# A change to a kernel

A Trainium2 kernel in Tile. Each change is traced through the code before it is run; then its result is given, and at the end why.

## The inputs

From the reference program:

~~~python
D_MODEL = 1024
BATCH = 1
SEQ = 512
DEPTH = 1
S5_WIDTH = D_MODEL // 2
S5_GROUP_SIZE = 16
S5_GROUPS = S5_WIDTH // S5_GROUP_SIZE
S5_STATE = 64
S5_DT_MIN = 1e-3
S5_DT_MAX = 1e-1
POOL_WIDTH = D_MODEL // 2
POOL_WINDOWS = (2, 4, 8, 16)
POOL_GROUP_SIZE = POOL_WIDTH // len(POOL_WINDOWS)
ATTN_HEADS = 16
HEAD_DIM = 64
ATTN_WIDTH = ATTN_HEADS * HEAD_DIM
ATTN_PATTERNS = ((128, 1), (512, 4), (2048, 16))
ATTN_BLOCK = 64
N_BRANCHES = 3
IN_WIDTH = S5_WIDTH + POOL_WIDTH + 3 * ATTN_WIDTH + N_BRANCHES * D_MODEL
D_FF = 4 * D_MODEL
NORM_EPS = 1e-6
NEG_INF = -1e30
kernel_name = 'hybrid_s5_pool_dilated_attn_encoder'
_drawn_inputs = setup_inputs
def setup_inputs(seed: int = 0) -> dict:
    key = jax.random.key(seed)
    ks = jax.random.split(key, 24)
    f32 = jnp.float32
    def nrm(k, shape, scale):
        return jax.random.normal(k, shape, f32) * scale
    G, N, P = S5_GROUPS, S5_STATE, S5_GROUP_SIZE
    n_idx = jnp.arange(N, dtype=f32)
    return {
        'x': nrm(ks[0], (BATCH, SEQ, D_MODEL), 1.0),
        'norm_mix': 1.0 + nrm(ks[1], (DEPTH, D_MODEL), 0.02),
        'w_in': nrm(ks[2], (DEPTH, D_MODEL, IN_WIDTH), D_MODEL ** -0.5),
        's5_lam_re': -0.5 + nrm(ks[3], (DEPTH, 2, G, N), 0.01),
        's5_lam_im': math.pi * n_idx + nrm(ks[4], (DEPTH, 2, G, N), 0.01),
        's5_log_dt': jax.random.uniform(ks[5], (DEPTH, 2, G), f32, math.log(S5_DT_MIN), math.log(S5_DT_MAX)),
        's5_b_re': nrm(ks[6], (DEPTH, 2, G, N, P), (2 * P) ** -0.5),
        's5_b_im': nrm(ks[7], (DEPTH, 2, G, N, P), (2 * P) ** -0.5),
        's5_c_re': nrm(ks[8], (DEPTH, 2, G, P, N), N ** -0.5),
        's5_c_im': nrm(ks[9], (DEPTH, 2, G, P, N), N ** -0.5),
        's5_d': nrm(ks[10], (DEPTH, S5_WIDTH), 1.0),
        's5_w_glu': nrm(ks[11], (DEPTH, S5_WIDTH, S5_WIDTH), S5_WIDTH ** -0.5),
        'pool_w': nrm(ks[12], (DEPTH, len(POOL_WINDOWS), POOL_GROUP_SIZE, POOL_GROUP_SIZE), POOL_GROUP_SIZE ** -0.5),
        'pool_scale': 1.0 + nrm(ks[13], (DEPTH, POOL_WIDTH), 0.1),
        'w_branch_s5': nrm(ks[14], (DEPTH, S5_WIDTH, D_MODEL), S5_WIDTH ** -0.5),
        'w_branch_pool': nrm(ks[15], (DEPTH, POOL_WIDTH, D_MODEL), POOL_WIDTH ** -0.5),
        'w_branch_attn': nrm(ks[16], (DEPTH, ATTN_WIDTH, D_MODEL), ATTN_WIDTH ** -0.5),
        'w_out': nrm(ks[17], (DEPTH, D_MODEL, D_MODEL), D_MODEL ** -0.5),
        'norm_mlp': 1.0 + nrm(ks[18], (DEPTH, D_MODEL), 0.02),
        'w_up': nrm(ks[19], (DEPTH, D_MODEL, D_FF), D_MODEL ** -0.5),
        'w_down': nrm(ks[20], (DEPTH, D_FF, D_MODEL), D_FF ** -0.5),
        'norm_final': 1.0 + nrm(ks[21], (D_MODEL,), 0.02),
    }
def setup_inputs(seed=0):
    import zlib
    import numpy as np
    out = dict(_drawn_inputs(seed))
    spreads = {}
    factors = {'norm_mix': 4.517,
     's5_lam_re': 8.0,
     's5_b_re': 3.334,
     's5_b_im': 3.39,
     's5_c_re': 3.368,
     's5_c_im': 3.361,
     'norm_mlp': 3.419,
     'norm_final': 2.757}
    for name, (base, spread) in spreads.items():
        noise = np.random.default_rng([zlib.crc32(name.encode()), seed]).standard_normal(out[name].shape)
        drawn = base * np.exp(spread * noise) if base else spread * noise
        out[name] = jnp.asarray(drawn.astype(out[name].dtype))
    for name, factor in factors.items():
        out[name] = (out[name] * factor).astype(out[name].dtype)
    return out
~~~

## The kernel

This version passes the check below.

~~~python
from contextlib import ExitStack
import numpy as np
import concourse.bass as bass
import concourse.tile as tile
from concourse import mybir
from concourse._compat import with_exitstack
F32 = mybir.dt.float32
F32R = mybir.dt.float32r
I32 = mybir.dt.int32
AF = mybir.ActivationFunctionType
ALU = mybir.AluOpType
PSUM = bass.MemoryType.PSUM
MUL, ADD, SUB = ALU.mult, ALU.add, ALU.subtract
L = 512
D = 1024
H = 16
DFF = 4096
EPS = 1e-6
MAGIC = 12582912.0
LOG2E = 1.4426950408889634
LN2_HI = 0.693359375
LN2_LO = -2.12194440054690583e-4
TWO_PI_A = 6.28125
TWO_PI_B = 0.0019350051879882812
TWO_PI_C = 3.0199157e-07
INV_2PI = 0.15915494309189535
PI = 3.1415925
GELU_C = 0.7978845608028654
NZ = 59
ET = mybir.EngineType
MANUAL = {ET.PE, ET.Pool}
def ap(t, off, dims):
    return bass.AP(t.tensor, t.offset + off, dims)
def part(t):
    return list(t.ap[0])
@with_exitstack
def trunk(ctx: ExitStack, tc: tile.TileContext, a: dict, out, dbg=None):
    nc = tc.nc
    VE, SE, GE, TE, SP = nc.vector, nc.scalar, nc.gpsimd, nc.tensor, nc.sync
    dbg = dbg or {}
    ctx.enter_context(tc.manual_schedule(engines=MANUAL))
    def pool(name, bufs=1, **kw):
        return ctx.enter_context(tc.tile_pool(name=name, bufs=bufs, reuse_waits="tile", **kw))
    def fr(t):
        return t.bitcast(F32)
    def dump(name, t):
        if name in dbg:
            SP.dma_start(out=dbg[name], in_=t)
    const = pool("const")
    gv_p = pool("gv")
    small = pool("small", 8)
    raw_p = pool("raw", 3)
    w_p = pool("w", 2)
    z_p = pool("z", NZ)
    ps_p = pool("ps", 8, space=PSUM)
    def z(dt=F32, n=512):
        t = z_p.tile([128, 512], dt, tag="z", name="z")
        return t if n == 512 else t[:, 0:n]
    def zr():
        return z(F32R)
    def ps():
        return ps_p.tile([128, 512], F32, tag="ps", name="ps")
    def sm(n=1):
        t = small.tile([128, 4], F32, tag="sm", name="sm")
        return t[:, 0:n]
    def raw():
        return raw_p.tile([128, 1024], F32, tag="raw", name="raw")
    def copy(eng, o, i, scale=1.0):
        if eng is SE:
            SE.activation(out=o, in_=i, func=AF.Copy, scale=scale)
        elif scale != 1.0:
            eng.tensor_scalar(out=o, in0=i, scalar1=scale, scalar2=1.0, op0=MUL, op1=MUL)
        else:
            eng.tensor_copy(out=o, in_=i)
    def tt(o, i, j, op, eng=None):
        (eng or VE).tensor_tensor(out=o, in0=i, in1=j, op=op)
    def stt(o, i, s, j, op0, op1):
        VE.scalar_tensor_tensor(out=o, in0=i, scalar=s, in1=j, op0=op0, op1=op1)
    def ts(o, i, s1, s2, op0, op1, eng=None):
        (eng or VE).tensor_scalar(out=o, in0=i, scalar1=s1, scalar2=s2, op0=op0, op1=op1)
    def split(h, l, src, scale=1.0, he=None, le=None):
        copy(he or SE, h, src, scale)
        if scale != 1.0:
            stt(l, src, scale, fr(h), MUL, SUB)
        else:
            tt(l, src, fr(h), SUB, le)
    def mm3(o, wh, wl, xh, xl, first, last):
        TE.matmul(o, wh, xh, start=first, stop=False)
        TE.matmul(o, wh, xl, start=False, stop=False)
        TE.matmul(o, wl, xh, start=False, stop=last)
    pieces = []
    state = {"raw": 0, "split": 0}
    raws, splits = {}, {}
    def add_piece(src, kind="w"):
        pieces.append((src, kind))
        return len(pieces) - 1
    def emit_raw(i):
        src = pieces[i][0]
        A, B = src.shape[1], src.shape[2]
        r = raw()[:, 0:A * B].rearrange("p (a b) -> p a b", a=A)
        SP.dma_start(out=r, in_=src)
        raws[i] = r
    def emit_split(i):
        src, kind = pieces[i]
        A, B = src.shape[1], src.shape[2]
        r = raws.pop(i)
        if kind == "z":
            hs, ls = [], []
            for k in range(A):
                h, l = zr(), zr()
                split(h, l, r[:, k])
                hs.append(h)
                ls.append(l)
            splits[i] = (hs, ls)
            return
        h = w_p.tile([128, 1024], F32R, tag="wh", name="wh")[:, 0:A * B].rearrange("p (a b) -> p a b", a=A)
        l = w_p.tile([128, 1024], F32R, tag="wl", name="wl")[:, 0:A * B].rearrange("p (a b) -> p a b", a=A)
        split(h, l, r)
        splits[i] = ([h[:, k] for k in range(A)], [l[:, k] for k in range(A)])
    def prefetch(i, ahead=1, raw_ahead=3):
        while state["raw"] <= min(i + raw_ahead, len(pieces) - 1):
            emit_raw(state["raw"])
            state["raw"] += 1
        while state["split"] <= min(i + ahead, len(pieces) - 1):
            emit_split(state["split"])
            state["split"] += 1
    def piece(i):
        prefetch(i)
        return splits[i]
    def cols(w, c0, n=128):
        return w[:, c0:c0 + n].rearrange("(k p) f -> p k f", p=128)
    def rows(w, k0, nk, c0, n=512):
        return w[k0 * 128:(k0 + nk) * 128, c0:c0 + n].rearrange("(k p) f -> p k f", p=128)
    w_in, w_out, w_up, w_down = a["w_in"], a["w_out"], a["w_up"], a["w_down"]
    C_POOL, C_Q, C_K, C_V, C_G = 512, 1024, 2048, 3072, 4096
    P_v = [[add_piece(rows(w_in, 2 * i, 2, C_V + 512 * hf), "z" if hf == 0 else "w") for i in range(4)] for hf in range(2)]
    P_s5 = [add_piece(cols(w_in, 128 * j)) for j in range(4)]
    P_qk = []
    for i in range(8):
        P_qk.append((add_piece(cols(w_in, C_K + 128 * i)), add_piece(cols(w_in, C_Q + 128 * i))))
    P_pool = [add_piece(cols(w_in, C_POOL + 128 * j)) for j in range(4)]
    P_c1 = [(add_piece(cols(w_in, C_G + 2048 + 128 * m)), add_piece(cols(a["w_branch_attn"], 128 * m))) for m in range(8)]
    P_c2, P_c3 = [], []
    for lst, off, w in ((P_c2, 1024, a["w_branch_pool"]), (P_c3, 0, a["w_branch_s5"])):
        for m in range(0, 8, 2):
            g0 = add_piece(cols(w_in, C_G + off + 128 * m))
            b = add_piece(cols(w, 128 * m, 256))
            g1 = add_piece(cols(w_in, C_G + off + 128 * (m + 1)))
            lst.append((g0, b, g1))
    P_wo = [[add_piece(rows(w_out, 2 * i, 2, 512 * hf), "w" if hf == 0 else "z") for i in range(4)] for hf in range(2)]
    P_up, P_dn = [], []
    for g in range(4):
        P_up.append([add_piece(cols(w_up, 1024 * g + 128 * m)) for m in range(8)])
        P_dn.append([[add_piece(rows(w_down, 8 * g + 2 * i, 2, 512 * hf), "z" if (g == 3 and hf == 1) else "w")
                      for i in range(4)] for hf in range(2)])
    ident = const.tile([128, 128], F32, name="ident")
    mhalf = const.tile([128, 1], F32, name="mhalf")
    GE.memset(mhalf, -0.5)
    def gvec(name):
        g = gv_p.tile([128, D], F32, tag="g", name="g")
        SP.dma_start(out=g, in_=ap(a[name], 0, [[0, 128], [1, D]]))
        return g
    def rstd(ss):
        ms = sm()
        ts(ms, ss, 1.0 / D, EPS, MUL, ADD, GE)
        rs = sm()
        tt(rs, ms, mhalf, ALU.pow, GE)
        return rs
    def to_feature(src, hT, lT, t):
        for q in range(2):
            p = ps()
            for k in range(4):
                TE.transpose(p[:, k * 128:k * 128 + 128], src[:, (4 * q + k) * 128:(4 * q + k + 1) * 128], ident)
            for k in range(4):
                o = slice(t * 128, t * 128 + 128)
                split(hT[4 * q + k][:, o], lT[4 * q + k][:, o], p[:, k * 128:k * 128 + 128])
    right1 = tc.alloc_tile_pool(name="s5", bufs=1, side="right", reuse_waits="tile")
    prep_p = tc.alloc_tile_pool(name="prep", bufs=1, side="right", reuse_waits="tile")
    XS = right1.tile([128, 64, 2, 2, 16], F32, name="XS")
    Ud = tc.dram_tile([512, 512], F32, name="Ud")
    Fd = tc.dram_tile([2, 8, 4, 2, 512], F32, name="Fd")
    Kd = tc.dram_tile([512, 240], F32, name="Kd")
    xT_h = [zr() for _ in range(8)]
    xT_l = [zr() for _ in range(8)]
    xts = []
    for t in range(4):
        x = w_p.tile([128, 1024], F32, tag=("wh", "wl")[t % 2], name="xt")
        SP.dma_start(out=x, in_=a["x"][t * 128:t * 128 + 128, :])
        xts.append(x)
        if t == 0:
            SP.dma_start(out=ident, in_=a["ident"])
            g_mix = gvec("norm_mix")
        if t < 2:
            prefetch(0, -1, (1, 3)[t] - 1 + (t == 1))
    vt = [[None] * 2 for _ in range(4)]
    def v_evac(t, hf, p):
        vt[t][hf] = z()
        copy(SE, vt[t][hf], p)
    for t in range(4):
        x = xts[t]
        sq = prep_p.tile([128, 1024], F32, tag="sq", name="sq")
        ss = sm()
        SE.activation(out=sq, in_=x, func=AF.Square, accum_out=ss)
        rs = rstd(ss)
        stt(x, x, rs, g_mix, MUL, MUL)
        to_feature(x, xT_h, xT_l, t)
        p = ps()
        o = slice(t * 128, t * 128 + 128)
        for i in range(4):
            hs, ls = piece(P_v[0][i]) if t == 0 else splits[P_v[0][i]]
            for kk in range(2):
                k = 2 * i + kk
                mm3(p, xT_h[k][:, o], xT_l[k][:, o], hs[kk], ls[kk], k == 0, k == 7)
        v_evac(t, 0, p)
    def tokmajor(P, lhs_h, lhs_l, nk_per=2):
        acc = [ps() for _ in range(4)]
        n = len(P) * nk_per
        for i, pi in enumerate(P):
            hs, ls = piece(pi)
            for kk in range(nk_per):
                k = i * nk_per + kk
                for t in range(4):
                    o = slice(t * 128, t * 128 + 128)
                    mm3(acc[t], lhs_h[k][:, o], lhs_l[k][:, o], hs[kk], ls[kk], k == 0, k == n - 1)
        return acc
    acc = tokmajor(P_v[1], xT_h, xT_l)
    for t in range(4):
        v_evac(t, 1, acc[t])
    def s5_prep():
        lre = prep_p.tile([64, 64], F32, name="lre")
        lim = prep_p.tile([64, 64], F32, name="lim")
        ldt = prep_p.tile([64, 1], F32, name="ldt")
        SP.dma_start(out=lre, in_=a["s5_lam_re"])
        SP.dma_start(out=lim, in_=a["s5_lam_im"])
        SP.dma_start(out=ldt, in_=a["s5_log_dt"])
        cnt = [0]
        def tl(n=64):
            cnt[0] += 1
            return prep_p.tile([64, n], F32, name=f"sp{cnt[0]}")
        def neg(o, i):
            ts(o, i, -1.0, 1.0, MUL, MUL)
        def rnd(o, i, mul, add=0.0):
            ts(o, i, mul, add, MUL, ADD)
            ts(o, o, MAGIC, -MAGIC, ADD, ADD)
        def exp_to(o, x, n):
            xc, k, r, p = tl(n), tl(n), tl(n), tl(n)
            ts(xc, x, -87.0, 88.0, ALU.max, ALU.min)
            rnd(k, xc, LOG2E)
            stt(r, k, -LN2_HI, xc, MUL, ADD)
            stt(r, k, -LN2_LO, r, MUL, ADD)
            ts(p, r, 1.0 / 5040, 1.0 / 720, MUL, ADD)
            tt(p, p, r, MUL)
            for c in (1.0 / 120, 1.0 / 24, 1.0 / 6, 0.5, 1.0):
                stt(p, p, c, r, ADD, MUL)
            ts(k, k, 127.0, 8388608.0, ADD, MUL)
            ki = prep_p.tile([64, n], I32, name=f"ki{n}")
            VE.tensor_copy(out=ki, in_=k)
            stt(o, p, 1.0, ki.bitcast(F32), ADD, MUL)
        dt = tl(1)
        exp_to(dt, ldt, 1)
        xre, th, er, sn, cs = tl(), tl(), tl(), tl(), tl()
        ts(xre, lre, dt, 1.0, MUL, MUL)
        ts(th, lim, dt, 1.0, MUL, MUL)
        exp_to(er, xre, 64)
        for o, quarter in ((sn, 0.0), (cs, 0.25)):
            k, r = tl(), tl()
            rnd(k, th, INV_2PI, quarter)
            stt(r, k, -TWO_PI_A, th, MUL, ADD)
            stt(r, k, -TWO_PI_B, r, MUL, ADD)
            stt(r, k, -TWO_PI_C, r, MUL, ADD)
            if quarter:
                ts(r, r, PI / 2, PI, ADD, ALU.min)
            ts(r, r, PI, -PI, ALU.min, ALU.max)
            SE.activation(out=o, in_=r, func=AF.Sin)
        P = prep_p.tile([64, 9, 2, 64], F32, name="P")
        VE.memset(P[:, 0, 0], 1.0)
        VE.memset(P[:, 0, 1], 0.0)
        tt(P[:, 1, 0], er, cs, MUL)
        tt(P[:, 1, 1], er, sn, MUL)
        m2 = prep_p.tile([64, 8, 2, 64], F32, name="m2")
        sg = prep_p.tile([64, 2, 64], F32, name="sg")
        m3 = prep_p.tile([64, 8, 2, 64], F32, name="m3")
        def cmul(dst, e0, n, br, bi, add=True):
            neg(sg[:, 0], bi)
            VE.tensor_copy(out=sg[:, 1], in_=bi)
            sw = P[:, e0, 1]
            sw = ap(sw, 0, [part(sw), [128, n], [-64, 2], [1, 64]])
            tt(m2[:, :n], sw, ap(sg, 0, [part(sg), [0, n], [64, 2], [1, 64]]), MUL)
            tt(dst, P[:, e0:e0 + n], ap(br, 0, [part(br), [0, n], [0, 2], [1, 64]]), MUL)
            if add:
                tt(dst, dst, m2[:, :n], ADD)
        cmul(P[:, 2:3], 1, 1, P[:, 1, 0], P[:, 1, 1])
        cmul(P[:, 3:5], 1, 2, P[:, 2, 0], P[:, 2, 1])
        cmul(P[:, 5:9], 1, 4, P[:, 4, 0], P[:, 4, 1])
        den, t1, t2, fre, fim, am = tl(), tl(), tl(), tl(), tl(), tl()
        tt(t1, lre, lre, MUL)
        tt(t2, lim, lim, MUL)
        tt(t1, t1, t2, ADD)
        VE.reciprocal(out=den, in_=t1)
        ts(am, P[:, 1, 0], -1.0, 1.0, ADD, MUL)
        tt(t1, am, lre, MUL)
        tt(t2, P[:, 1, 1], lim, MUL)
        tt(t1, t1, t2, ADD)
        tt(fre, t1, den, MUL)
        tt(t1, P[:, 1, 1], lre, MUL)
        tt(t2, am, lim, MUL)
        tt(t1, t1, t2, SUB)
        tt(fim, t1, den, MUL)
        Fw = prep_p.tile([64, 8, 2, 64], F32, name="Fw")
        cmul(m3, 1, 8, fre, fim, False)
        tt(Fw[32:64], m3[32:64], m2[32:64], ADD)
        rv = Fw[0:32, 7]
        rv = ap(rv, 0, [part(rv), [-128, 8], [1, 128]])
        tt(rv, m3[0:32].rearrange("p e r n -> p e (r n)"), m2[0:32].rearrange("p e r n -> p e (r n)"), ADD)
        for d in range(2):
            for ri in range(2):
                SP.dma_start(
                    out=ap(Fd, ri * 32768 + d * 2048, [[64, 32], [4096, 8], [1, 64]]),
                    in_=Fw[d * 32:(d + 1) * 32, :, ri],
                )
        pv = m3
        PT = []
        for i in range(2):
            if i == 0:
                VE.tensor_copy(out=pv[:, :, 0], in_=P[:, 0:8, 0])
                neg(pv[:, :, 1], P[:, 0:8, 1])
            else:
                neg(pv[:, :, 0], P[:, 0:8, 1])
                neg(pv[:, :, 1], P[:, 0:8, 0])
            tp = ps().rearrange("p (e g) -> p e g", e=8)
            for e in range(8):
                TE.transpose(tp[:, e], pv[:, e].rearrange("p r n -> p (r n)"), ident[0:64, 0:64])
            o = right1.tile([128, 8, 2, 32], F32, name=f"PT{i}")
            VE.tensor_copy(out=o[:, :, 0], in_=tp[:, :, 0:32])
            src = tp[:, 7, 32:64]
            VE.tensor_copy(out=o[:, :, 1], in_=ap(src, 0, [part(src), [-64, 8], [1, 32]]))
            PT.append(o)
        ff = prep_p.tile([64, 2, 2, 64], F32, name="ff")
        VE.tensor_copy(out=ff[:, 0, 0], in_=fre)
        VE.tensor_copy(out=ff[:, 0, 1], in_=fre)
        neg(ff[:, 1, 0], fim)
        VE.tensor_copy(out=ff[:, 1, 1], in_=fim)
        tp = ps().rearrange("p (e g) -> p e g", e=8)
        for i in range(2):
            TE.transpose(tp[:, i], ff[:, i].rearrange("p r n -> p (r n)"), ident[0:64, 0:64])
        TE.transpose(tp[:, 2], P[:, 8].rearrange("p r n -> p (r n)"), ident[0:64, 0:64])
        fs = prep_p.tile([128, 2, 64], F32, name="fs")
        VE.tensor_copy(out=fs, in_=tp[:, 0:2])
        Bb = right1.tile([128, 65, 16], F32, name="Bb")
        VE.memset(Bb[:, 64], 0.0)
        for dd in range(2):
            b1, b2 = z(), z()
            for i, (x1, x2) in enumerate((("s5_bn_re", "s5_bn_im"), ("s5_bn_im", "s5_bn_re"))):
                o = slice(i * 64, i * 64 + 64)
                SP.dma_start(out=b1[o], in_=a[x1][dd])
                SP.dma_start(out=b2[o], in_=a[x2][dd])
            def bq(i):
                t = fs[:, i, 32 * dd:32 * dd + 32]
                return ap(t, 0, [part(t), [1, 32], [0, 16]])
            v3 = lambda t: t.rearrange("p (g q) -> p g q", q=16)
            o = Bb[:, 32 * dd:32 * dd + 32]
            tt(v3(b2), v3(b2), bq(1), MUL)
            tt(o, v3(b1), bq(0), MUL)
            tt(o, o, v3(b2), ADD)
        A8 = right1.tile([128, 2, 2, 2, 16], F32, name="A8")
        for gp in range(2):
            o = slice(gp * 64, gp * 64 + 64)
            for ri in range(2):
                src = tp[ri * 64:ri * 64 + 64, 2]
                src = ap(src, gp, [part(src), [32, 2], [2, 16]])
                if ri == 0:
                    VE.tensor_copy(out=A8[o, 0, 0], in_=src)
                    VE.tensor_copy(out=A8[o, 0, 1], in_=src)
                else:
                    neg(A8[o, 1, 0], src)
                    VE.tensor_copy(out=A8[o, 1, 1], in_=src)
        return PT, Bb, A8
    def unit_quanta(pi, hT, lT, done, ks=range(8), sub=None):
        box = {}
        q = []
        n = len(ks)
        def quantum(i):
            if i == 0:
                box["w"] = piece(pi)
                box["p"] = ps()
            hs, ls = box["w"]
            wh, wl = hs[i], ls[i]
            if sub is not None:
                wh, wl = wh[:, sub], wl[:, sub]
            mm3(box["p"], wh, wl, hT[ks[i]], lT[ks[i]], i == 0, i == n - 1)
            if i == n - 1:
                done(box["p"])
        return [lambda i=i: quantum(i) for i in range(n)]
    def run(qs):
        for q in qs:
            q()
    def s5_u_done(j):
        def f(up):
            us = z().rearrange("p (s c) -> p s c", s=8)
            copy(SE, us.rearrange("p s c -> p c s"), up.rearrange("p (c s) -> p c s", s=8))
            SP.dma_start(out=Ud[128 * j:128 * j + 128, :], in_=us.rearrange("p s c -> p (s c)"))
        return f
    def load_U(j):
        U = z().rearrange("p (g c) -> p g c", g=8)
        for s in range(8):
            SP.dma_start(
                out=U[16 * s:16 * s + 16],
                in_=ap(Ud, 128 * j * 512 + s * 64, [[512, 16], [16 * 512, 8], [1, 64]]),
            )
        return U
    for j in range(4):
        run(unit_quanta(P_s5[j], xT_h, xT_l, s5_u_done(j)))
        if j == 1:
            PT, Bb, A8 = s5_prep()
    prep_p.release()
    att_p = tc.alloc_tile_pool(name="att", bufs=1, side="right", reuse_waits="tile")
    qst, khh, kll, T_t = {}, {}, {}, {}
    def k_done(i):
        def f(p):
            for b in range(2):
                h = 2 * i + b
                u, o = slice(64 * b, 64 * b + 64), slice(64 - 64 * b, 128 - 64 * b)
                kh, kl = zr(), zr()
                copy(SE, kh[u], p[u])
                tt(kl[u], p[u], fr(kh[u]), SUB)
                copy(SE, kh[o], p[u])
                tt(kl[o], p[u], fr(kh[u]), SUB)
                khh[h], kll[h] = kh, kl
        return f
    def q_done(i):
        def f(p):
            for b in range(2):
                h = 2 * i + b
                u, o = slice(64 * b, 64 * b + 64), slice(64 - 64 * b, 128 - 64 * b)
                qs = zr()
                copy(SE, qs[u], p[u], 0.125)
                stt(qs[o], p[u], 0.125, fr(qs[u]), MUL, SUB)
                qst[h] = qs
        return f
    def load_T(h):
        t = att_p.tile([128, 896], F32, tag="T", name="T", bufs=2)
        SP.dma_start(out=t, in_=a["ttab"][h])
        T_t[h] = t
    probs = {}
    mx, den = {}, {}
    def s_quantum(h, t):
        def f():
            if t == 0:
                mx[h], den[h] = sm(4), sm(4)
                probs[h] = []
            p = ps()
            lh = qst[h][:, t * 128:t * 128 + 128]
            TE.matmul(p, lh, khh[h], start=True, stop=False)
            TE.matmul(p, lh, kll[h], start=False, stop=True)
            s = att_p.tile([128, 512], F32, tag="S", name="S", bufs=12)
            o = 384 - 128 * t
            VE.tensor_tensor_reduce(out=s, in0=p, in1=T_t[h][:, o:o + 512], scale=1.0, scalar=-3e38,
                                    op0=ADD, op1=ALU.max, accum_out=mx[h][:, t:t + 1])
            probs[h].append(s)
            if t == 3:
                nm = sm(4)
                ts(nm, mx[h], -1.0, 1.0, MUL, MUL)
                rd = sm(4)
                for i in range(4):
                    SE.activation(out=probs[h][i], in_=probs[h][i], func=AF.Exp, bias=nm[:, i:i + 1],
                                  accum_out=den[h][:, i:i + 1])
                VE.reciprocal(out=rd, in_=den[h])
                for i in range(4):
                    ts(probs[h][i], probs[h][i], rd[:, i:i + 1], 1.0, MUL, MUL, GE)
        return f
    pts = {}
    evac_i = [0]
    def t_quantum(h, kt):
        def f():
            p = ps()
            for t in range(4):
                TE.transpose(p[:, t * 128:t * 128 + 128], probs[h][t][:, kt * 128:kt * 128 + 128], ident)
            o = z()
            copy(SE if evac_i[0] % 2 else VE, o, p)
            evac_i[0] += 1
            pts[h, kt] = o
        return f
    yT_h, yT_l = {}, {}
    avp = {}
    def av_quantum(i, kt):
        def f():
            if kt == 0:
                avp[i] = ps()
            for b in range(2):
                h = 2 * i + b
                c = h % 8 * 64
                TE.matmul(avp[i][64 * b:64 * b + 64], vt[kt][h // 8][:, c:c + 64], pts[h, kt],
                          start=kt == 0, stop=kt == 3)
            if kt == 3:
                yT_h[i], yT_l[i] = zr(), zr()
                split(yT_h[i], yT_l[i], avp[i])
        return f
    def s5_W_load(j, d):
        F, B = [z(), z()], [z(), z()]
        for ri in range(2):
            SP.dma_start(out=F[ri], in_=ap(Fd, ri * 32768 + d * 2048 + j * 512, [[4096, 8], [0, 16], [1, 512]]))
            SP.dma_start(out=B[ri], in_=ap(a[("s5_bq_re", "s5_bq_im")[ri]], (j * 2 + d) * 8192, [[0, 8], [512, 16], [1, 512]]))
        return F, B
    def s5_W(F, B):
        W, t = [z(), z()], z()
        tt(t, F[1], B[1], MUL, GE)
        tt(W[0], F[0], B[0], MUL)
        tt(W[0], W[0], t, SUB)
        t = z()
        tt(t, F[1], B[0], MUL, GE)
        tt(W[1], F[0], B[1], MUL)
        tt(W[1], W[1], t, ADD)
        return W
    def s5_S(j, d, W, U):
        def f():
            p = ps()
            sp = p.rearrange("p (r g c) -> p r g c", r=2, g=4)
            for ri in range(2):
                for gp in range(4):
                    for gpar in range(2):
                        g = 2 * gp + gpar
                        TE.matmul(sp[64 * gpar:64 * gpar + 64, ri, gp], W[ri][:, 64 * g:64 * g + 64], U[:, g],
                                  start=True, stop=True)
            copy(VE, XS[:, :, :, d, 4 * j:4 * j + 4].rearrange("p c r g -> p r g c"), sp)
        return f
    def s5_scan():
        X = XS[:, 0]
        p0 = part(X)
        st = right1.tile([128, 2, 2, 2, 2, 16], F32, name="st")
        def at(c, rev=False):
            dstep = 16 + 64 * (63 - 2 * c)
            if rev:
                return ap(X, c * 64 + 32, [p0, [-32, 2], [dstep, 2], [1, 16]])
            return ap(X, c * 64, [p0, [32, 2], [dstep, 2], [1, 16]])
        def step(i):
            b = i % 2
            tt(st[:, b, 0], at(i - 1), A8[:, 0], MUL, GE)
            tt(st[:, b, 1], at(i - 1, True), A8[:, 1], MUL, GE)
            tt(st[:, b, 0], st[:, b, 0], st[:, b, 1], ADD, GE)
            tt(at(i), at(i), st[:, b, 0], ADD, GE)
        return [lambda i=i: step(i) for i in range(1, 64)]
    upool = []
    def pool_u_done(g):
        def f(p):
            upool.append(z())
            copy(SE, upool[g], p)
        return f
    ypool_h, ypool_l = {}, {}
    pm_q = []
    def pool_mix(g):
        u = pl_p.tile([128, 528], F32, tag="u", name="u", bufs=1)
        VE.memset(u[:, 0:8], 0.0)
        VE.memset(u[:, 520:528], 0.0)
        copy(SE, u[:, 8:520], upool[g])
        cur, n = u, 528
        sh = 1
        for lev in range(g + 1):
            nn = n - sh
            nx = pl_p.tile([128, 528], F32, tag="ua", name="ua", bufs=2)
            tt(nx[:, 0:nn], cur[:, 0:nn], cur[:, sh:sh + nn], ADD)
            cur, n = nx, nn
            sh *= 2
        win = 2 << g
        left, right = win // 2, win // 2 - 1
        s0 = 8 - left
        o = pl_p.tile([128, 512], F32, tag="po", name="po", bufs=1)
        stt(o, cur[:, s0:s0 + 512], 1.0 / win, u[:, 8:520], MUL, SUB)
        for x0, n in ((0, left), (512 - right, right)):
            if n:
                e = sm(4) if n <= 4 else pl_p.tile([128, 8], F32, tag="e", name="e", bufs=2)
                e = e[:, 0:n]
                c = 0 if x0 == 0 else 8
                tt(e, cur[:, s0 + x0:s0 + x0 + n], icnt[:, g, c:c + n], MUL)
                tt(o[:, x0:x0 + n], e, u[:, 8 + x0:8 + x0 + n], SUB)
        h, l = zr(), zr()
        split(h, l, o)
        def f():
            p = ps()
            mm3(p, pw_h[:, g], pw_l[:, g], h, l, True, True)
            y = z()
            ts(y, p, psc[:, g:g + 1], 1.0, MUL, MUL)
            ypool_h[g] = pl_p.tile([128, 512], F32R, name=f"yph{g}")
            ypool_l[g] = pl_p.tile([128, 512], F32R, name=f"ypl{g}")
            split(ypool_h[g], ypool_l[g], y)
        pm_q.append(f)
    scan = []
    FB, Wt, Ut = {}, {}, {}
    def W_load(b):
        if b < 8:
            if b % 2 == 0:
                Ut[b // 2] = load_U(b // 2)
            FB[b] = s5_W_load(b // 2, b % 2)
    def W_ops(b):
        if b < 8:
            Wt[b] = s5_W(*FB.pop(b))
    def W_mm(b):
        if b < 8:
            s5_S(b // 2, b % 2, Wt.pop(b), Ut[b // 2])()
    W_load(0)
    W_load(1)
    W_ops(0)
    load_T(0)
    load_T(1)
    run(unit_quanta(P_qk[0][0], xT_h, xT_l, k_done(0)))
    run(unit_quanta(P_qk[0][1], xT_h, xT_l, q_done(0)))
    for i in range(9):
        main = []
        if i < 7:
            main += unit_quanta(P_qk[i + 1][0], xT_h, xT_l, k_done(i + 1))
            main += unit_quanta(P_qk[i + 1][1], xT_h, xT_l, q_done(i + 1))
        else:
            for g in (0, 1) if i == 7 else (2, 3):
                main += unit_quanta(P_pool[g], xT_h, xT_l, pool_u_done(g))
        for s in range(8):
            if s % 4 == 0:
                W_load(2 * i + s // 4 + 2)
                W_ops(2 * i + s // 4 + 1)
            if i >= 1:
                if s in (6, 7):
                    av_quantum(i - 1, s - 6)()
                t_quantum(2 * (i - 1) + s // 4, s % 4)()
            if i >= 2 and s < 2:
                av_quantum(i - 2, s + 2)()
            main[2 * s]()
            main[2 * s + 1]()
            if i < 8:
                s_quantum(2 * i + s // 4, s % 4)()
                if s in (3, 7) and 2 * i + 2 + s // 4 < H:
                    load_T(2 * i + 2 + s // 4)
            if s in (2, 6):
                W_mm(2 * i + s // 4)
            if i == 4 and s == 0:
                scan = s5_scan()
            for _ in range(2):
                if scan:
                    scan.pop(0)()
    av_quantum(7, 2)()
    av_quantum(7, 3)()
    att_p.release()
    pl_p = tc.alloc_tile_pool(name="pl", bufs=1, side="right", reuse_waits="tile")
    icnt = pl_p.tile([128, 4, 16], F32, name="icnt")
    SP.dma_start(out=icnt, in_=ap(a["icnt"], 0, [[0, 128], [16, 4], [1, 16]]))
    psc = pl_p.tile([128, 4], F32, name="psc")
    SP.dma_start(out=psc, in_=a["pool_scale"])
    pwr = pl_p.tile([128, 4, 128], F32, name="pwr")
    SP.dma_start(out=pwr, in_=a["pool_w"].rearrange("g c d -> c g d"))
    pw_h = pl_p.tile([128, 4, 128], F32R, name="pw_h")
    pw_l = pl_p.tile([128, 4, 128], F32R, name="pw_l")
    split(pw_h, pw_l, pwr)
    for g in range(4):
        pool_mix(g)
    acc = {}
    def gate(pi, hTl):
        box = {}
        def done(p):
            box["th"] = z()
            SE.activation(out=box["th"], in_=p, func=AF.Tanh, scale=0.5)
        return box, unit_quanta(pi, xT_h, xT_l, done)
    def branch_done(box, m, stage):
        def f(p):
            if stage == 0:
                acc[m] = z()
                stt(acc[m], box["th"], 1.0, p, ADD, MUL)
                return
            t = box["th"]
            stt(t, t, 1.0, p, ADD, MUL)
            if stage == 1:
                tt(acc[m], acc[m], t, ADD, GE)
            else:
                tt(acc[m], acc[m], t, ADD)
                mT_h[m], mT_l[m] = zr(), zr()
                split(mT_h[m], mT_l[m], acc[m], 0.5)
        return f
    mT_h, mT_l = {}, {}
    Yv, YT = {}, {}
    def s5_V(j):
        VT, M, X2 = {}, {}, {}
        C = [z().rearrange("p (d g q) -> p d g q", d=2, g=16)[:, :, 0:8] for _ in range(2)]
        C = []
        for nm in ("s5_cn_re", "s5_cn_im"):
            c = z(n=256)
            for half in range(2):
                SP.dma_start(out=c[half * 64:half * 64 + 64], in_=a[nm][j])
            C.append(c)
        for d in range(2):
            for gq in range(2):
                def pb(i):
                    x = PT[i][:, 0, d, 8 * j + 4 * gq:8 * j + 4 * gq + 1]
                    return ap(x, 0, [part(x), [1, 4], [64, 8], [0, 16]])
                def cb(c):
                    x = c[:, (d * 8 + 4 * gq) * 16:(d * 8 + 4 * gq) * 16 + 1]
                    return ap(x, 0, [part(x), [16, 4], [0, 8], [1, 16]])
                t, v = z(), z()
                v4 = lambda x: x.rearrange("p (g t q) -> p g t q", g=4, t=8)
                tt(v4(t), cb(C[1]), pb(1), MUL, GE)
                tt(v4(v), cb(C[0]), pb(0), MUL)
                tt(v, v, t, ADD)
                VT[d, gq] = v.rearrange("p (g x) -> p g x", g=4)
        for d in range(2):
            X2[d] = z().rearrange("p (g c) -> p g c", g=8)
            VE.memset(X2[d][:, :, 0 if d == 0 else 63:1 if d == 0 else 64], 0.0)
            for ri in range(2):
                for gpar in range(2):
                    i_ = XS[64 * gpar:64 * gpar + 64, :, ri, d, 4 * j:4 * j + 4].rearrange("p c g -> p g c")
                    o = X2[d][64 * ri:64 * ri + 64, gpar:8:2]
                    if d == 0:
                        copy(SE, o[:, :, 1:64], i_[:, :, 0:63])
                    else:
                        copy(SE, o[:, :, 0:63], i_[:, :, 1:64])
        U = load_U(j)
        def kq():
            p = ps()
            kp = p.rearrange("p (g d x) -> p g d x", g=2, d=2)
            for gq in range(2):
                for d in range(2):
                    for gi in range(4):
                        dgi = d * 32 + 8 * j + 4 * gq + gi
                        TE.matmul(kp[32 * gi:32 * gi + 32, gq, d], Bb[:, dgi:dgi + 2].rearrange("p g q -> p (g q)"),
                                  VT[d, gq][:, gi], start=True, stop=True)
            Kw = z(n=480).rearrange("p (g x) -> p g x", g=2)
            copy(SE, Kw[:, :, 0:128], kp[:, :, 1])
            copy(SE, Kw[:, :, 128:240], kp[:, :, 0, 16:128])
            tt(Kw[:, :, 112:128], kp[:, :, 0, 0:16], Kw[:, :, 112:128], ADD)
            for gq in range(2):
                stt(Kw[:, gq, 112:128], i16, dgs[:, 2 * j + gq:2 * j + gq + 1], Kw[:, gq, 112:128], MUL, ADD)
            for gi in range(4):
                SP.dma_start(
                    out=ap(Kd, (128 * j + 16 * gi) * 240, [[240, 16], [64 * 240, 2], [1, 240]]),
                    in_=Kw[32 * gi:32 * gi + 16],
                )
            for gq in range(2):
                M[gq] = z().rearrange("p (g x) -> p g x", g=4)
                for s in range(8):
                    SP.dma_start(
                        out=M[gq][16 * s:16 * s + 16],
                        in_=ap(Kd, (128 * j + 64 * gq) * 240 + (7 - s) * 16, [[240, 16], [16 * 240, 4], [1, 128]]),
                    )
        def yq():
            p = ps()
            yp = p.rearrange("p (g x) -> p g x", g=4)
            for gp in range(4):
                for w in range(3):
                    for gpar in range(2):
                        g = 2 * gp + gpar
                        gq, gi = g // 4, g % 4
                        if w == 0:
                            lh, rh = U[:, g], M[gq][:, gi]
                        else:
                            lh, rh = X2[w - 1][:, g], VT[w - 1, gq][:, gi]
                        TE.matmul(yp[64 * gpar:64 * gpar + 64, gp], lh, rh, start=w == 0, stop=w == 2)
            b = j // 2
            if j % 2 == 0:
                Yv[b] = [z().rearrange("p (t g q) -> p t g q", t=4, g=8) for _ in range(2)]
            for th in range(2):
                copy(SE, Yv[b][th][:, :, 4 * (j % 2):4 * (j % 2) + 4].rearrange("p t g q -> p g t q"),
                     yp.rearrange("p g (t q) -> p g t q", t=8)[:, :, 4 * th:4 * th + 4])
        return kq, yq
    dgs = const.tile([128, 8], F32, name="dgs")
    i16 = const.tile([128, 16], F32, name="i16")
    SP.dma_start(out=dgs, in_=a["s5_dq"])
    SP.dma_start(out=i16, in_=a["ident16"])
    Y2, Y_h, Y_l = {}, {}, {}
    def s5_yT(b):
        def f():
            for gpar in range(2):
                YT[2 * b + gpar] = z()
            for th in range(2):
                p = ps()
                tp = p.rearrange("p (t a c) -> p t a c", t=4, a=2)
                for t in range(4):
                    TE.transpose(p[:, t * 128:t * 128 + 128], Yv[b][th][:, t].rearrange("p g q -> p (g q)"), ident)
                for gpar in range(2):
                    o = YT[2 * b + gpar].rearrange("p (c t) -> p t c", t=8)
                    copy(VE, o[:, 4 * th:4 * th + 4], tp[:, :, gpar])
            for gpar in range(2):
                y = YT[2 * b + gpar]
                t = z()
                SE.activation(out=t, in_=y, func=AF.Square)
                stt(t, t, 0.044715, y, MUL, MUL)
                tt(t, t, y, ADD, GE)
                SE.activation(out=t, in_=t, func=AF.Tanh, scale=GELU_C)
                stt(y, t, 1.0, y, ADD, MUL)
                x = 2 * b + gpar
                Y2[x] = y
                Y_h[x], Y_l[x] = zr(), zr()
                split(Y_h[x], Y_l[x], y)
        return f
    glu_w = {}
    def load_glu():
        for kx in range(4):
            r = raw()[:, 0:512]
            SP.dma_start(out=r, in_=a["w_glu"][128 * kx:128 * kx + 128, :])
            h, l = zr(), zr()
            split(h, l, r)
            glu_w[kx] = (h, l)
    ys_h, ys_l = {}, {}
    def glu(x):
        def f():
            p = ps()
            o = slice(128 * x, 128 * x + 128)
            for kx in range(4):
                h, l = glu_w[kx]
                mm3(p, h[:, o], l[:, o], Y_h[kx], Y_l[kx], kx == 0, kx == 3)
            t = z()
            SE.activation(out=t, in_=p, func=AF.Tanh, scale=0.25)
            stt(t, t, 1.0, Y2[x], ADD, MUL)
            ys_h[x], ys_l[x] = zr(), zr()
            split(ys_h[x], ys_l[x], t, 0.25)
        return f
    vq = {}
    def prep_V(j):
        def f():
            vq[j] = s5_V(j)
        return f
    def kq(j):
        return lambda: vq[j][0]()
    def yq(j):
        return lambda: vq[j][1]()
    side = [(0, prep_V(0)), (12, kq(0)), (4, prep_V(1)), (8, kq(1)), (6, yq(0)), (0, prep_V(2)), (12, kq(2)),
            (6, yq(1)), (0, prep_V(3)), (4, s5_yT(0)), (8, kq(3)), (6, yq(2)), (12, yq(3)), (4, s5_yT(1)), (14, glu(0)),
            (1, glu(1)), (1, glu(2)), (1, glu(3))]
    wait_n = [0]
    def side_step():
        wait_n[0] += 1
        while side and wait_n[0] >= side[0][0]:
            wait_n[0] = 0
            side.pop(0)[1]()
    for m in range(8):
        box, qs = gate(P_c1[m][0], None)
        qs += unit_quanta(P_c1[m][1], yT_h, yT_l, branch_done(box, m, 0))
        for i, q in enumerate(qs):
            q()
            if m < 4 and i == 7 and pm_q:
                pm_q.pop(0)()
            if m >= 7:
                side_step()
    for n, (g0, b, g1) in enumerate(P_c2):
        for pi, m, sub in ((g0, 2 * n, slice(0, 128)), (g1, 2 * n + 1, slice(128, 256))):
            box, qs = gate(pi, None)
            qs += unit_quanta(b, ypool_h, ypool_l, branch_done(box, m, 1), ks=range(4), sub=sub)
            for i, q in enumerate(qs):
                q()
                side_step()
        if n == 1:
            load_glu()
    for n, (g0, b, g1) in enumerate(P_c3):
        if n == 0:
            ga, gb = gate(g0, None), gate(g1, None)
            for q in ga[1] + gb[1]:
                q()
                side_step()
            while side:
                side_step()
            gates = (ga[0], gb[0])
        for pi, m, sub in ((g0, 2 * n, slice(0, 128)), (g1, 2 * n + 1, slice(128, 256))):
            if n == 0:
                box = gates[m]
            else:
                box, qs = gate(pi, None)
                run(qs)
            run(unit_quanta(b, ys_h, ys_l, branch_done(box, m, 2), ks=range(4), sub=sub))
    pl_p.release()
    right1.release()
    h_p = tc.alloc_tile_pool(name="h", bufs=1, side="right", reuse_waits="tile")
    h_t = [h_p.tile([128, 1024], F32, name=f"h{t}") for t in range(4)]
    for t in range(4):
        SP.dma_start(out=h_t[t], in_=a["x"][t * 128:t * 128 + 128, :])
    g_mlp = gvec("norm_mlp")
    def add_h(t, hf, p):
        o = h_t[t][:, 512 * hf:512 * hf + 512]
        tt(o, p, o, ADD)
    mh = [mT_h[m] for m in range(8)]
    ml = [mT_l[m] for m in range(8)]
    acc0 = tokmajor(P_wo[0], mh, ml)
    for t in range(4):
        add_h(t, 0, acc0[t])
    hT_h = [zr() for _ in range(8)]
    hT_l = [zr() for _ in range(8)]
    def tok_inner(P, lh, ll, t):
        p = ps()
        o = slice(t * 128, t * 128 + 128)
        for i in range(4):
            hs, ls = piece(P[i]) if t == 0 else splits[P[i]]
            for kk in range(2):
                k = 2 * i + kk
                mm3(p, lh[k][:, o], ll[k][:, o], hs[kk], ls[kk], k == 0, k == 7)
        return p
    hn_t = {}
    def norm2(t):
        hn = h_p.tile([128, 1024], F32, tag="hn", name="hn", bufs=2)
        ss = sm()
        SE.activation(out=hn, in_=h_t[t], func=AF.Square, accum_out=ss)
        rs = rstd(ss)
        stt(hn, h_t[t], rs, g_mlp, MUL, MUL)
        hn_t[t] = hn
    for t in range(4):
        p = tok_inner(P_wo[1], mh, ml, t)
        add_h(t, 1, p)
        norm2(t)
        if t >= 1:
            to_feature(hn_t[t - 1], hT_h, hT_l, t - 1)
    def relu2(p, aT_h, aT_l):
        r = z()
        SE.activation(out=r, in_=p, func=AF.Relu)
        tt(r, r, r, MUL)
        h, l = zr(), zr()
        split(h, l, r)
        aT_h.append(h)
        aT_l.append(l)
    for g in range(4):
        aT_h, aT_l = [], []
        m0 = 0
        if g == 0:
            us = []
            for half in range(2):
                o = slice(256 * half, 256 * half + 256)
                for m in range(2):
                    if half == 0:
                        us.append((piece(P_up[0][m]), ps()))
                    (hs, ls), p = us[m]
                    for k in range(8):
                        mm3(p[:, o], hs[k], ls[k], hT_h[k][:, o], hT_l[k][:, o], k == 0, k == 7)
                if half == 0:
                    to_feature(hn_t[3], hT_h, hT_l, 3)
            for m in range(2):
                relu2(us[m][1], aT_h, aT_l)
            m0 = 2
        for m in range(m0, 8):
            run(unit_quanta(P_up[g][m], hT_h, hT_l, lambda p: relu2(p, aT_h, aT_l)))
        accs = tokmajor(P_dn[g][0], aT_h, aT_l)
        for t in range(4):
            add_h(t, 0, accs[t])
        if g < 3:
            accs = tokmajor(P_dn[g][1], aT_h, aT_l)
            for t in range(4):
                add_h(t, 1, accs[t])
    g_fin = gvec("norm_final")
    for t in range(4):
        p = tok_inner(P_dn[3][1], aT_h, aT_l, t)
        add_h(t, 1, p)
        o = h_p.tile([128, 1024], F32, tag="hn", name="hn", bufs=2)
        ss = sm()
        SE.activation(out=o, in_=h_t[t], func=AF.Square, accum_out=ss)
        rs = rstd(ss)
        stt(o, h_t[t], rs, g_fin, MUL, MUL)
        SP.dma_start(out=out[t * 128:t * 128 + 128, :], in_=o)
    h_p.release()
def _layout(inp):
    f = np.ascontiguousarray
    d = {}
    d["x"] = f(inp["x"].reshape(L, D))
    for n in ("norm_mix", "norm_mlp"):
        d[n] = f(inp[n].reshape(D))
    d["norm_final"] = f(inp["norm_final"])
    for n in ("w_in", "w_branch_pool", "w_branch_attn", "w_out", "w_up", "w_down", "pool_w"):
        d[n] = f(inp[n][0])
    perm = lambda w: f(w.reshape(2, 8, 2, 16, -1).transpose(0, 2, 1, 3, 4).reshape(512, -1))
    d["w_branch_s5"] = perm(inp["w_branch_s5"][0])
    wg = perm(inp["s5_w_glu"][0])
    d["w_glu"] = f(perm(f(wg.T)).T)
    d["pool_scale"] = f(inp["pool_scale"][0].reshape(4, 128).T)
    d["s5_lam_re"] = f(inp["s5_lam_re"].reshape(64, 64))
    d["s5_lam_im"] = f(inp["s5_lam_im"].reshape(64, 64))
    d["s5_log_dt"] = f(inp["s5_log_dt"].reshape(64, 1))
    for c in ("re", "im"):
        b = inp["s5_b_" + c][0]
        d["s5_bn_" + c] = f(b.transpose(0, 2, 1, 3).reshape(2, 64, 512))
        d["s5_bq_" + c] = f(b.reshape(2, 4, 8, 64, 16).transpose(1, 0, 4, 2, 3).reshape(4, 2, 16, 512))
        cc = inp["s5_c_" + c][0]
        d["s5_cn_" + c] = f(cc.reshape(2, 4, 8, 16, 64).transpose(1, 4, 0, 2, 3).reshape(4, 64, 256))
    dq = np.zeros((4, 32, 8), np.float32)
    dq[:, :16] = inp["s5_d"][0].reshape(4, 2, 4, 16).transpose(2, 3, 0, 1).reshape(4, 16, 8)
    d["s5_dq"] = f(dq.reshape(128, 8))
    d["ident"] = np.eye(128, dtype=np.float32)
    i16 = np.zeros((4, 32, 16), np.float32)
    i16[:, :16] = np.eye(16, dtype=np.float32)
    d["ident16"] = f(i16.reshape(128, 16))
    dist = np.arange(896)[None, :] - 384 - np.arange(128)[:, None]
    ad = np.abs(dist)
    c = (ad <= 64).astype(np.int64) + ((ad % 4 == 0) & (ad <= 256)) + (ad % 16 == 0)
    lnc = np.where(c > 0, np.log(np.maximum(c, 1)), -1e30)
    slopes = np.exp2(-8.0 * np.arange(1, H + 1) / H)
    d["ttab"] = f((lnc[None] - slopes[:, None, None] * ad[None]).astype(np.float32))
    ic = np.ones((4, 16), np.float64)
    t = np.arange(L)
    for g in range(4):
        win = 2 << g
        left, right = win // 2, win // 2 - 1
        cnt = np.minimum(t + right + 1, L) - np.maximum(t - left, 0)
        ic[g, 0:left] = 1.0 / cnt[0:left]
        if right:
            ic[g, 8:8 + right] = 1.0 / cnt[L - right:]
    d["icnt"] = f(ic.astype(np.float32))
    return d
def kernel(**inputs):
    import concourse.bacc as _bacc
    from concourse.bass_utils import run_bass_kernel_spmd as _run
    lay = _layout({k: np.asarray(v) for k, v in inputs.items()})
    nc = _bacc.Bacc("TRN2", target_bir_lowering=False, num_devices=1)
    arrays, aps = {}, {}
    for name, arr in lay.items():
        arrays[f"in_{name}_dram"] = arr
        aps[name] = nc.dram_tensor(f"in_{name}_dram", arr.shape, mybir.dt.from_np(arr.dtype), kind="ExternalInput").ap()
    o = nc.dram_tensor("out_0_dram", (L, D), F32, kind="ExternalOutput").ap()
    with tile.TileContext(nc) as tc:
        trunk(tc, aps, o)
    r = _run(nc, [arrays], core_ids=[0])
    return r.results[0]["out_0_dram"].reshape(1, L, D)
~~~

## The check

Each version is built for the chip and then run in the instruction-level simulator with its race detector on. The run must end, and the outputs must be finite and agree with the reference within bounds. A version can fail by a data race, a semaphore race, a deadlock, NaN or inf, wrong values, a read of memory that it has not written, or a refusal by the build. The simulator fills memory that was never written with NaN and refuses most reads of bytes that still belong to an earlier tile. Tile gives a tile its slot at its first write; tiles of one tag take their slots in the order in which the code first writes them, while other ready work may be reordered; a deadlock over slots is found when the kernel is built.

## Change 1, to the kernel above

~~~diff
--- before.py
+++ after.py
@@ -28,7 +28,7 @@
 GELU_C = 0.7978845608028654
 NZ = 59
 ET = mybir.EngineType
-MANUAL = {ET.PE, ET.Pool}
+MANUAL = {ET.PE, ET.Pool, ET.DVE, ET.Activation, ET.SP}
 def ap(t, off, dims):
     return bass.AP(t.tensor, t.offset + off, dims)
 def part(t):
~~~

### Trace

1. The single hunk widens `MANUAL` from `{ET.PE, ET.Pool}` to all five engines. It feeds `tc.manual_schedule(engines=MANUAL)`. No buffer, shape, index or instruction changes. By its name the call fixes those engines to code order; its body is left out. Pools are touched through slot waits, among them: `raw` (3), `wh`/`wl` (2 each), `z` (59), `ps` (8), `sm` (8), `S` (12), `T` (2), `g` (1).

2. Values and races: the dataflow is identical and Tile still derives the waits. The new risk is a queue head waiting for a slot whose release sits behind it in code order. The test per tag: at each first write, are the tiles with a reader later in the code fewer than `bufs`? If so, with every tile counted that the writing instruction itself or later code still accesses, code order itself is a valid serial schedule.

3. Tag `raw`, start-up. `prefetch(0, -1, (1, 3)[t] - 1 + (t == 1))` gives `raw_ahead` 0 at t=0 and 3 at t=1. At t=0, `emit_raw(0)`. At t=1, `state["raw"] <= 3` emits raws 1, 2, 3. `ahead=-1` emits no split. Four raw tiles meet 3 slots.

4. Raw 3's `SP.dma_start(out=r, in_=src)` needs raw 0's slot. Its readers are `split(h, l, r[:, k])` from `piece(P_v[0][0])`, later in the code. With SP fixed, the loads of `xts[2]` and `xts[3]` queue behind raw 3. Does split 0 depend on them? ScalarE order is Square(x0), the `to_feature` splits for t=0, then split 0. These need x0, `ident`, `g_mix`, all issued before raw 3. Piece 0 is kind "z", so it needs no `wh` slot. This wait resolves.

5. `piece(0)` emits no raw, then splits 0, 1. `piece(1)` emits raw 4 and split 2; raw 4 needs a slot held by raw 1, whose split is earlier. `piece(2)`: raw 5, split 3; held are 3, 4, so it fits. Steady state: before `piece(i)`, raws go to i+2, splits to i, so two are live and raw i+3 is the third. Closed.

6. Tags `wh`/`wl`. x0 and x2 fill both `wh` slots, x1 and x3 both `wl` slots. `P_v[0]` is pieces 0 to 3, `P_v[1]` is 4 to 7 with kind "w". In the t=0 trip, `piece(P_v[0][3])` calls `prefetch(3)` with `ahead=1`, so `emit_split(4)` is traced inside t=0. It writes a `wh` tile by `copy(SE, h, src)` and a `wl` tile by `tt(l, src, fr(h), SUB)` on VectorE.

7. The `wh` write: x0's last readers are the t=0 transposes, earlier in the code, so ScalarE gets that slot.

8. The `wl` write: both slots hold x1 and x3. x1 is freed only after `stt(x, x, rs, g_mix, MUL, MUL)` on VectorE for t=1 and the `TE.transpose` reads that follow. That `stt` comes after split 4's `tt` in code. In the passing version VectorE could run the `stt` first. With `ET.DVE` in `MANUAL` it stays behind the `tt`; the Trainium skill, page "PSUM — Partial Sum Buffer", states that the VectorE queue is strict FIFO. The cycle: `tt` waits for a `wl` slot, the slot waits for x1's transposes, these wait for the t=1 `stt`, which waits behind the `tt`.

9. Can slot assignment break it? Tiles of one tag are first written in code order, so x1 and x3 take their slots before piece 4's `wl`. x3's DMA is issued once raw 3 gets its slot (step 4), and even without x3 landing, piece 4's tile may not pass it. Both holders are released only through VectorE work behind the blocked `tt`. The cycle holds on every schedule.

10. Remaining places, briefly. `load_glu` takes a fourth `raw` tile while two prefetched raws are live; each glu raw is split at once, so three suffice. `load_T` at s=3 follows the last read of the head it replaces. `gvec("norm_final")` follows the last `g_mlp` read. In the branch stage, `splits[b]` is read again after `piece(g1)` splits the next piece: b, g1, next make three `wh` tiles, but g1's matmuls precede in TensorE order while the split is traced before them, so next needs g0's slot with b and g1 live. That waits on g1's matmuls, which need VectorE and ScalarE work already done, so it resolves. The `z` count against 59 is not formed here.

11. Weighing: no race or value fault is introduced. The `wl` cycle of step 8 is certain once VectorE follows code order, and it lies in the first loop trip. A slot deadlock is found at build, before any simulation. The forecast is a deadlock.

Verdict before the run: it deadlocks (chance of passing: 4 in 100).

### Result

The version deadlocked.

~~~text
DeadlockException: Deadlock detected!
Tile wl_220 (needed by I-222, InstTensorTensor from kernel.py::76) is waiting for a slot of tag 'wl' (without tag= or offset=, a tile's tag is its name) of pool 'w' (bufs=2); all of that tag's slots are held by xt_116, xt_126.
Tile raw_418 (needed by I-419, InstDMACopy from kernel.py::101) is waiting for a slot of tag 'raw' (without tag= or offset=, a tile's tag is its name) of pool 'raw' (bufs=3); all of that tag's slots are held by raw_185, raw_201, raw_217.
If the tiles on a line above must be live at the same time, raise bufs= for their tag or give some of them another tag.
  line 1005, in kernel: with tile.TileContext(nc) as tc:
~~~

## Trying a fix

Step 8 found it: `wl_220` is piece 4's low half, holders `xt_116` and `xt_126` are x1 and x3; `raw_418` is a follower. The repair must trace that split later. Step 10 missed two likewise early splits, at `piece(g1)` and `P_up[0][1]`.

~~~diff
--- before.py
+++ after.py
@@ -92,4 +92,5 @@
     state = {"raw": 0, "split": 0}
     raws, splits = {}, {}
+    late = set()
     def add_piece(src, kind="w"):
         pieces.append((src, kind))
@@ -126,5 +127,8 @@
             state["split"] += 1
     def piece(i):
-        prefetch(i)
+        if i in late:
+            prefetch(i, 0, 2)
+        else:
+            prefetch(i)
         return splits[i]
     def cols(w, c0, n=128):
@@ -148,4 +152,5 @@
             g1 = add_piece(cols(w_in, C_G + off + 128 * (m + 1)))
             lst.append((g0, b, g1))
+            late.add(g1)
     P_wo = [[add_piece(rows(w_out, 2 * i, 2, 512 * hf), "w" if hf == 0 else "z") for i in range(4)] for hf in range(2)]
     P_up, P_dn = [], []
@@ -154,4 +159,5 @@
         P_dn.append([[add_piece(rows(w_down, 8 * g + 2 * i, 2, 512 * hf), "z" if (g == 3 and hf == 1) else "w")
                       for i in range(4)] for hf in range(2)])
+    late.update((P_v[0][3], P_up[0][1]))
     ident = const.tile([128, 128], F32, name="ident")
     mhalf = const.tile([128, 1], F32, name="mhalf")
~~~

At late pieces no next split is traced; the following `piece` call traces it after the holders' last reads. `raw_ahead` 2 leaves two raws live, so `load_glu` still fits in 3. The next call's second raw waits on the split traced right after it, which needs nothing behind that raw. Code order holds at most about 56 `z` tiles of 59, and its `S` and `ps` tiles fit in 12 and 8. No tile grows; a miscounted tag is the main risk. Chance of passing: 84 in 100.

The patched version passed the check.

The pass confirms that the four hunks together build with all five engines manual and agree with the reference. It does not prove `late.add(g1)` or `P_up[0][1]` alone, and nothing ran on a chip. The patch cures the fault and gives up one split's lead at each late piece. "The repair must trace that split later" is too strong: the message also names a larger `bufs=` or another tag, and neither was tried. "Step 10 missed two": it named and cleared the `piece(g1)` split. "the following `piece` call": in `P_c2` that call, `piece(b)`, splits nothing; the next g0 does.

## Why change 1 failed

The deciding rule comes from the code and the message: on an engine held to code order, a slot wait cannot be met by work behind it on that engine. Before the change VectorE was outside `MANUAL`, so the `stt` that x1's release needs could go ahead of the split's `tt`.

On a chip. The build stops while the instructions are being ordered, so no program exists and nothing reaches a chip.

The trace in hindsight. Steps 6 and 8 decided it; the message confirms the tag and the instruction kind. Step 1 guessed `manual_schedule` from its name, and the result bears the guess out.

Step 10 is false three times. "needs g0's slot": g1 already took it, so b and g1 hold both `wh` slots. "so it resolves": at n=2 of `P_c2`, g1 spans side steps 77 to 84. The blocked split's ScalarE copy precedes the `Yv` copies of `yq(3)` (step 79), the transposes of `s5_yT(1)` (step 83) need them, and g1's last matmuls follow those transposes. That is a second cycle on a reading of the code; no run showed it alone. "a fourth `raw` tile": with two prefetched raws live, each tile of `load_glu` is the third, so the count is wrong although three slots do suffice.

Step 10 also passes over `piece(P_up[0][1])`, which would split the third `P_up` piece while the first two are still read in half 1. That split would stand ahead of the `to_feature` splits that half 1 needs. The `z` count that step 10 left open gave no deadlock in the patched version.

To carry over. When an engine is added to `manual_schedule`, check at each first write, on any engine and prefetched writes included, that a holder of the tag's slots can be released by work that does not wait for that write, through data or through a fixed queue. Follow the release through every instruction interleaved on the other fixed queues.
